# A change to a kernel

A Trainium2 kernel in Tile for eight cores. Each change is traced through the code before it is run; then its result is given, and at the end why.

## The inputs

From the reference program:

~~~python
D_MODEL = 1024
BATCH = 1
SEQ = 256
DEPTH = 1
CHUNK = 64
N_META = 16
POOL_WIDTH = 512
POOL_WINDOWS = (2, 4, 8, 16)
POOL_GROUPS = len(POOL_WINDOWS)
POOL_GROUP_DIM = POOL_WIDTH // POOL_GROUPS
POOL_OUT_DIM = D_MODEL // POOL_GROUPS
CONV_WIDTH = 512
CONV_KERNEL = 31
N_BRANCHES = 2
IN_COLS = POOL_WIDTH + 2 * CONV_WIDTH + N_BRANCHES * D_MODEL
N_EXPERTS = 32
TOP_K = 4
D_EXPERT = D_MODEL
SWIGLU_LIMIT = 7.0
SWIGLU_ALPHA = 1.702
MOE_BLOCK = 256
RMS_EPS = 1e-5
LN_EPS = 1e-5
kernel_name = "hybrid_pool_conformerconv_moe_block"
_drawn_inputs = setup_float32
def setup_float32(seed: int = 0) -> dict:
    key = jax.random.key(0)
    ks = jax.random.split(key, 24)
    f32 = jnp.float32
    n = lambda k, s, sc: jax.random.normal(k, s, f32) * sc
    L_ = DEPTH
    return {
        "x": n(ks[0], (BATCH, SEQ, D_MODEL), 1.0),
        "meta_tokens": n(ks[1], (N_META, D_MODEL), 1.0),
        "norm_mix_g": 1.0 + n(ks[2], (L_, D_MODEL), 0.05),
        "w_in": n(ks[3], (L_, D_MODEL, IN_COLS), D_MODEL ** -0.5),
        "b_in": n(ks[4], (L_, IN_COLS), 0.02),
        "w_pool_grp": n(ks[5], (L_, POOL_GROUPS, POOL_GROUP_DIM, POOL_OUT_DIM), POOL_GROUP_DIM ** -0.5),
        "pool_scale": 1.0 + n(ks[6], (L_, D_MODEL), 0.1),
        "w_dwconv": n(ks[7], (L_, CONV_KERNEL, CONV_WIDTH), CONV_KERNEL ** -0.5),
        "b_dwconv": n(ks[8], (L_, CONV_WIDTH), 0.02),
        "conv_ln_g": 1.0 + n(ks[9], (L_, CONV_WIDTH), 0.05),
        "conv_ln_b": n(ks[10], (L_, CONV_WIDTH), 0.02),
        "w_pw2": n(ks[11], (L_, CONV_WIDTH, D_MODEL), CONV_WIDTH ** -0.5),
        "b_pw2": n(ks[12], (L_, D_MODEL), 0.02),
        "w_out": n(ks[13], (L_, D_MODEL, D_MODEL), D_MODEL ** -0.5),
        "norm_ffn_g": 1.0 + n(ks[14], (L_, D_MODEL), 0.05),
        "router_w": n(ks[15], (L_, D_MODEL, N_EXPERTS), D_MODEL ** -0.5),
        "router_b": n(ks[16], (L_, N_EXPERTS), 0.01),
        "w_gate_up": n(ks[17], (L_, N_EXPERTS, D_MODEL, 2 * D_EXPERT), D_MODEL ** -0.5),
        "b_gate_up": n(ks[18], (L_, N_EXPERTS, 2 * D_EXPERT), 0.02),
        "w_down": n(ks[19], (L_, N_EXPERTS, D_EXPERT, D_MODEL), D_EXPERT ** -0.5),
        "b_down": n(ks[20], (L_, N_EXPERTS, D_MODEL), 0.02),
        "norm_final_g": 1.0 + n(ks[21], (D_MODEL,), 0.05),
    }
def setup_float32(seed=0):
    import zlib
    import numpy as np
    out = dict(_drawn_inputs(seed))
    spreads = {}
    factors = {'b_gate_up': 5.768, 'b_down': 6.568}
    for name, (base, spread) in spreads.items():
        noise = np.random.default_rng([zlib.crc32(name.encode()), seed]).standard_normal(out[name].shape)
        drawn = base * np.exp(spread * noise) if base else spread * noise
        out[name] = __import__('jax').numpy.asarray(drawn.astype(out[name].dtype))
    for name, factor in factors.items():
        out[name] = (out[name] * factor).astype(out[name].dtype)
    return out
def setup_inputs():
    return {k: jnp.asarray(v).astype(jnp.bfloat16) for k, v in setup_float32(0).items()}
~~~

## The kernel

This version passes the check below. Parts that the changes do not touch are left out, as marked.

~~~python
import concourse.bass as bass
from concourse import mybir
from concourse.libnrt import PhysicalAddress, get_dma_mask_from_physical, logical_to_physical_core_id
BF = mybir.dt.bfloat16
F32 = mybir.dt.float32
HF = mybir.dt.float16
ALU = mybir.AluOpType
ACT = mybir.ActivationFunctionType
AX = mybir.AxisListType
C8 = ("core_a", "core_b", "hbm")
RG = [list(range(8))]
D = 1024
NM = 16
L = 272
NE = 4
CAP = 64
EPS = 1e-5
def input_shard_spec():
    return {
        "w_pool_grp": (None, ("core_a", "core_b"), None, "hbm"),
        "pool_scale": (None, C8),
        "w_dwconv": (None, None, C8),
# ... lines 23 to 31 left out
def kernel(tc, ins, outs):
    nc = tc.nc
    out = outs[0]
    def sync_dep(later, earlier, why):
        tc.add_manual_dep(
            later.ins, earlier.ins.name,
            mybir.DependencyInfo(mybir.DependencyClass.Sync, mybir.DependencyReason.DATA),
            reason=why)
    def after(later, earlier):
        tc.add_manual_dep(
            later.ins, earlier.ins.name,
            mybir.DependencyInfo(mybir.DependencyClass.NoSync, mybir.DependencyReason.DATA),
            reason="issue order")
    def later(engine, first):
        class Later:
            def __getattr__(self, name):
                def call(*args, **kw):
                    i_ = getattr(engine, name)(*args, **kw)
                    after(i_, first)
                    return i_
                return call
        return Later()
    import contextlib
    with contextlib.ExitStack() as st:
        cst = st.enter_context(tc.tile_pool(name="cst", bufs=1))
        wp = st.enter_context(tc.tile_pool(name="wp", bufs=2))
        wpc = st.enter_context(tc.tile_pool(name="wpc", bufs=1))
        est = contextlib.ExitStack()
        sb = est.enter_context(tc.tile_pool(name="sb", bufs=1))
        c_all = cst.tile([128, 8, 128], HF, name="c_all")
        mixed_r = sb.tile([128, 256], HF, name="mixed_r")
        recv1 = cst.tile([128, 1024], HF, name="recv1")
        gates = sb.tile([128, 3, 256], HF, name="gates")
        pool_r = sb.tile([64, 256], HF, name="pool_r")
        hn_all = cst.tile([128, 8, 256], HF, name="hn_all")
        g_all = cst.tile([128, 2, 32], F32, name="g_all")
        recv2 = cst.tile([128, 2048], HF, name="recv2")
        o_all = cst.tile([128, 8, 131], F32, name="o_all")
        ones = cst.tile([128, 128], BF, name="ones")
        nc.vector.memset(ones[:], 1.0)
        ident = cst.tile([128, 128], BF, name="ident")
        nc.gpsimd.affine_select(ident[:], ones[:], pattern=[[-1, 128]], base=0, channel_multiplier=1,
                                compare_op=ALU.is_equal, fill=0.0)
        identh = cst.tile([128, 128], HF, name="identh")
        nc.vector.tensor_copy(identh[:], ident[:])
        tri = cst.tile([128, 128], BF, name="tri")
        nc.gpsimd.affine_select(tri[:], ones[:], pattern=[[1, 128]], base=0, channel_multiplier=-1,
                                compare_op=ALU.is_gt, fill=0.0)
        iota1 = cst.tile([128, CAP], F32, name="iota1")
        nc.gpsimd.iota(iota1[:], pattern=[[1, CAP]], base=1, channel_multiplier=0,
                       allow_small_or_imprecise_dtypes=True)
        nhalf = cst.tile([128, 4], F32, name="nhalf")
        nc.vector.memset(nhalf[:], -0.5)
        eps1 = cst.tile([128, 1], F32, name="eps1")
        nc.vector.memset(eps1[:], EPS)
        warm = cst.tile([128, 4], F32, name="warm")
        nc.scalar.activation(warm[:], nhalf[:], ACT.Sigmoid)
        wgu = ins["w_gate_up"]
        wdn = ins["w_down"]
        gu_t, dn_t = [], []
        AHEAD = 12
        sent = []
        def paced(n, **kw):
            i_ = nc.sync.dma_start(**kw)
            at = sent[-1][1] if sent else 0
            done = [j for j, end in sent if end <= at - AHEAD]
            if done:
                sync_dep(i_, done[-1], "pace")
            sent.append((i_, at + n))
        def load_gu(e, pool, ks=range(8)):
            if len(gu_t) == e:
                gu_t.append([])
            for k in ks:
                if k % 2 == 0:
                    t_ = pool.tile([128, 2, 2048], BF, name=f"gu{k}", tag=f"gu{k}")
                    gu_t[e] += [t_[:, 0], t_[:, 1]]
                for h in (slice(0, 1024), slice(1024, 2048)) if e or k else (slice(0, 2048),):
                    paced(4 if e or k else 8, out=gu_t[e][k][:, h], in_=wgu[0, e, k * 128:(k + 1) * 128, h])
        def load_dn(e, pool, pairs=False):
            d_l = []
            for k in range(4):
                if pairs:
                    if k % 2 == 0:
                        t2 = pool.tile([128, 2, 2, 1024], BF, name=f"dnp{k // 2}", tag=f"dnp{k // 2}")
                    t_ = t2[:, k % 2]
                else:
                    t_ = pool.tile([128, 2048], BF, name=f"dn{k}", tag=f"dn{k}")
                    t_ = t_[:].rearrange("p (a n) -> p a n", a=2 if e < NE - 1 else 8)
                d_l.append(t_)
                if e < NE - 1:
                    for a in range(2):
                        paced(4, out=t_[:, a], in_=wdn[0, e, (2 * k + a) * 128:(2 * k + a + 1) * 128, :])
                else:
                    src = wdn[0, e, :, k * 256:(k + 1) * 256].rearrange("(a p) n -> p a n", p=128)
                    for a, b in ((0, 4), (4, 7), (7, 8)) if k == 3 else ((0, 4), (4, 8)):
                        paced(b - a, out=t_[:, a:b], in_=src[:, a:b])
            dn_t.append(d_l)
        xt = [sb.tile([128, D], BF, name=f"x{i}") for i in range(2)]
        xm = sb.tile([NM, D], BF, name="xm", tag="xm")
        w_in = sb.tile([128, 8, 448], BF, name="w_in")
        wi = ins["w_in"][0].rearrange("(k p) n -> p k n", p=128)
        rows = sb.tile([64, 128], BF, name="rows")
        b5 = sb.tile([1, 448], BF, name="b5")
        nc.sync.dma_start(out=xt[0][:], in_=ins["x"][0, 0:128, :])
        nc.sync.dma_start(out=xt[1][:], in_=ins["x"][0, 128:256, :])
        nc.sync.dma_start(out=xm[:], in_=ins["meta_tokens"][:, :])
        load_gu(0, wp, [0])
        pid = nc.sync.partition_id()
        gate0 = (pid // 2) * 256 + (pid % 2) * 1024 + 1536
        nc.sync.dma_start(out=w_in[:, :, 64:128], in_=wi[:, :, bass.ds(512 + pid * 64, 64)])
        nc.sync.dma_start(out=w_in[:, :, 128:192], in_=wi[:, :, bass.ds(1024 + pid * 64, 64)])
        nc.sync.dma_start(out=w_in[:, :, 0:64], in_=wi[:, :, bass.ds(pid * 64, 64)])
        nc.sync.dma_start(out=w_in[:, :, 192:448], in_=wi[:, :, bass.ds(gate0, 256)])
        nc.vector.memset(rows[:], 0.0)
        nc.scalar.dma_start(out=rows[0:8, :], in_=ins["norm_mix_g"][0].rearrange("(r c) -> r c", c=128))
        nc.gpsimd.dma_start(out=rows[32:47, :], in_=ins["w_dwconv"][0, 0:30, :].rearrange("(r two) c -> r (two c)", two=2))
        nc.gpsimd.dma_start(out=rows[47:48, 0:64], in_=ins["w_dwconv"][0, 30:31, :])
        bi = ins["b_in"]
        nc.sync.dma_start(out=b5[:, 0:192].rearrange("o (a c) -> o a c", a=3),
                          in_=bi[:, 0:1536].rearrange("o (a c) -> o a c", a=3)[:, :, bass.ds(pid * 64, 64)])
        nc.sync.dma_start(out=b5[:, 192:448], in_=bi[:, bass.ds(gate0, 256)])
        nc.gpsimd.dma_start(out=rows[16:17, :], in_=ins["pool_scale"][:, :])
        nc.gpsimd.dma_start(out=rows[17:18, :], in_=ins["b_pw2"][:, :])
        nc.gpsimd.dma_start(out=rows[8:16, :], in_=ins["norm_ffn_g"][0].rearrange("(r c) -> r c", c=128))
        bdw = sb.tile([1, 64], BF, name="bdw")
        nc.gpsimd.dma_start(out=bdw[:], in_=ins["b_dwconv"][:, :])
        w_pool = sb.tile([64, 2, 128], BF, name="w_pool")
        nc.gpsimd.dma_start(out=w_pool[:], in_=ins["w_pool_grp"][0, 0].rearrange("(h p) n -> p h n", h=2))
        load_gu(0, wp, range(1, 8))
        load_dn(0, wp)
# ... lines 162 to 164 left out
        ident2 = sb.tile([128, 64], BF, name="ident2")
        nc.vector.tensor_tensor(ident2[:], ident[:, 0:64], ident[:, 64:128], op=ALU.add)
        vpid = nc.vector.partition_id()
        with tc.collective(replica_groups=RG, shared_outs=[c_all[:], gates[:], pool_r[:], mixed_r[:], recv1[:], hn_all[:], g_all[:], recv2[:], o_all[:]],
                           sems=15) as cc:
            s_c, s_r1, s_hn, s_g, s_f0, s_f2, s_f3, s_o0, s_o2, s_o3, s_ga, s_po, s_mx, s_f4, s_o4 = cc.sems
            with tc.psum_pool(name="psA", bufs=8) as pp:
                def bank(dt=F32):
                    n = 512 if dt == F32 else 1024
                    return pp.tile([128, n], dt, name="bank", tag="bank")
                pr_ps = bank(BF)
                nc.tensor.transpose(pr_ps[:, 0:64], rows[:], ident[0:64, 0:64])
                cols = cst.tile([128, 64], F32, name="cols")
                nc.vector.tensor_copy(cols[:], pr_ps[:, 0:64])
                g_mix = lambda k: cols[:, k:k + 1]
                g_ffn = lambda k: cols[:, 8 + k:9 + k]
                onel = sb.tile([1, L], BF, name="onel")
                nc.vector.memset(onel[:], 1.0)
                ss = sb.tile([128, 3], F32, name="ss")
                nc.vector.memset(ss[:], 1.0)
                junk = sb.tile([128, D], BF, name="junk", tag="tA0")
                junk2 = sb.tile([128, D], BF, name="junk2", tag="tA1")
                nc.scalar.activation(junk[:], xt[0][:], ACT.Square, accum_out=ss[:, 0:1])
                nc.vector.scalar_tensor_tensor(out=junk2[:], in0=xt[1][:], scalar=1.0, in1=xt[1][:], op0=ALU.mult,
                                               op1=ALU.mult, accum_out=ss[:, 1:2])
                junk3 = sb.tile([NM, D], BF, name="junk3", tag="tC")
                nc.scalar.activation(junk3[:], xm[:], ACT.Square, accum_out=ss[0:NM, 2:3])
                rs = sb.tile([128, 3], F32, name="rs")
                nc.vector.tensor_scalar(rs[:], ss[:], 1.0 / D, EPS, op0=ALU.mult, op1=ALU.add)
                pow_i = nc.gpsimd.tensor_tensor(rs[:], rs[:], nhalf[:, 0:3], op=ALU.pow)
                wdiag = sb.tile([128, 16, 64], BF, name="wdiag")
                wd_i = nc.gpsimd.tensor_tensor(
                    wdiag[:], ident2[:].unsqueeze(1).to_broadcast([128, 16, 64]),
                    cols[:, 32:48].unsqueeze(2).to_broadcast([128, 16, 64]), op=ALU.mult)
                after(wd_i, pow_i)
                def pool_dma(**kw):
                    after(nc.gpsimd.dma_start(**kw), wd_i)
                w_pw2 = sb.tile([128, 4, 128], BF, name="w_pw2")
                pool_dma(out=w_pw2[:], in_=ins["w_pw2"][0].rearrange("(p k) n -> p k n", k=4))
                lnr = sb.tile([1, 1024], BF, name="lnr")
                gfr = sb.tile([1, 1024], BF, name="gfr", tag="xm")
                pool_dma(out=lnr[:, 0:512], in_=ins["conv_ln_g"][:, :])
                pool_dma(out=lnr[:, 512:1024], in_=ins["conv_ln_b"][:, :])
                pool_dma(out=gfr[:], in_=ins["norm_ffn_g"][:, :])
                w_out = sb.tile([128, 2, 512], BF, name="w_out")
                pool_dma(out=w_out[:], in_=ins["w_out"][0].rearrange("(h p) n -> p h n", h=2))
                rw = sb.tile([128, 8, 32], BF, name="rw")
                pool_dma(out=rw[:], in_=ins["router_w"][0].rearrange("(p k) n -> p k n", k=8))
                rb = sb.tile([1, 32], BF, name="rb")
                pool_dma(out=rb[:], in_=ins["router_b"][:, :])
                bgu = cst.tile([9, NE, 2, 128], BF, name="bgu")
                for gi in range(2):
                    nc.vector.memset(bgu[:, :, gi, :], float(gi))
                pool_dma(out=bgu[0:8], in_=ins["b_gate_up"][0].rearrange("e (g m p) -> m e g p", g=2, p=128))
                e8 = cst.tile([9, 8, 64], BF, name="e8")
                nc.vector.memset(e8[:], 1.0)
                xs = [sb.tile([128, D], HF, name=f"xs{i}", tag=f"tA{i}") for i in range(2)]
                xsm = sb.tile([NM, D], HF, name="xsm", tag="tC")
                nc.vector.tensor_scalar(xs[0][:], xt[0][:], rs[:, 0:1], None, op0=ALU.mult)
                nc.vector.tensor_scalar(xsm[:], xm[:], rs[0:NM, 2:3], None, op0=ALU.mult)
                xs_i = nc.vector.tensor_scalar(xs[1][:], xt[1][:], rs[:, 1:2], None, op0=ALU.mult)
                vector = later(nc.vector, xs_i)
                xT = sb.tile([128, 8, L], HF, name="xT", tag="tD")
                for k in range(8):
                    tp = bank(HF)
                    ks = slice(k * 128, (k + 1) * 128)
                    nc.tensor.transpose(tp[:, 0:NM], xsm[:, ks], identh[0:NM, 0:NM])
                    nc.tensor.transpose(tp[:, NM:NM + 128], xs[0][:, ks], identh[:])
                    nc.tensor.transpose(tp[:, NM + 128:L], xs[1][:, ks], identh[:])
                    if k % 2:
                        nc.scalar.activation(xT[:, k, :], tp[:, 0:L], ACT.Copy, scale=g_mix(k))
                    else:
                        nc.vector.tensor_scalar(xT[:, k, :], tp[:, 0:L], g_mix(k), None, op0=ALU.mult)
                def proj(c0, t0, n=128):
                    ps = bank()
                    nc.tensor.matmul(ps[0:n, 0:L - t0], b5[:, c0:c0 + n], onel[:, t0:L], start=True, stop=False)
                    for k in range(8):
                        nc.tensor.matmul(ps[0:n, 0:L - t0], w_in[:, k, c0:c0 + n], xT[:, k, t0:L],
                                         start=False, stop=k == 7)
                    return ps
                ps_vg = proj(64, 0)
                a2 = sb.tile([128, 288], HF, name="a2")
                nc.vector.memset(a2[:], 0.0)
                sg = sb.tile([128, L], F32, name="sg", tag="sg")
# ... lines 249 to 251 left out
                ptab = cst.tile([128, 8, 4], F32, name="ptab")
# ... lines 253 to 255 left out
                pcoef = cst.tile([128, 4], F32, name="pcoef")
                vpar = vpid % 2
                w_pool2 = sb.tile([64, 2, 128], BF, name="w_pool2")
# ... lines 259 to 261 left out
                for t in range(2):
                    o_ = c_ps[:, t * 64:(t + 1) * 64]
                    nc.tensor.matmul(o_, ones[0:1, :], bdw[:], start=True, stop=False)
                    for pr in range(16):
                        k0 = 2 * pr + t * 128
                        nc.tensor.matmul(o_, a2[:, k0:k0 + 128], wdiag[:, pr, :], start=False, stop=pr == 15)
                c_sb = sb.tile([128, 128], HF, name="c_sb")
# ... lines 269 to 272 left out
                for h in range(2):
                    nc.scalar.activation(gates[:, h, :], proj(192 + h * 128, NM)[:, 0:256], ACT.Sigmoid)
                u = sb.tile([64, L], F32, name="u", tag="u")
                nc.vector.tensor_copy(u[:], ps_u[0:64, 0:L])
                win = [u]
                for i, w in enumerate((1, 2, 4, 8)):
                    s_ = sb.tile([64, L], F32, name=f"win{i}", tag="win", bufs=3)
                    lo = 2 * w - 1
                    nc.vector.tensor_tensor(s_[:, lo:L], win[-1][:, lo:L], win[-1][:, lo - w:L - w], op=ALU.add)
                    win.append(s_)
                dacc = u
                for g in range(4):
                    n_ = sb.tile([64, 256], HF if g == 3 else F32, name=f"dacc{g}", tag="dacc", bufs=2)
                    nc.vector.scalar_tensor_tensor(out=n_[:], in0=win[g + 1][:, NM:L], scalar=pcoef[0:64, g:g + 1],
                                                   in1=u[:, NM:L] if g == 0 else dacc[:], op0=ALU.mult,
                                                   op1=ALU.subtract if g == 0 else ALU.add)
                    dacc = n_
                def to_peer(*moves):
                    for arm in tc.SwitchCoreId([mybir.EngineType.Pool], n=128):
                        peer = logical_to_physical_core_id(arm.logical ^ 1, 0, trn_type="TRN2")
                        to = PhysicalAddress.from_phys(peer)
                        mask = get_dma_mask_from_physical(arm.pa.phys, peer)
                        assert mask == 0xffff
                        for dst, src, sem in moves:
                            cc.remote_dma(dst, src[arm.logical % 2], remote_sem=sem, pid=to.pnc, routing_id=to.rid,
                                          dma_engine_mask=mask)
                    for dst, src, sem in moves:
                        cc.wait_inc(sem, 16, acquire=[dst])
                to_peer((gates[:, 2, :], (gates[:, 1, :], gates[:, 0, :]), s_ga), (pool_r[:], [dacc[:]] * 2, s_po))
                def pool_dma1(**kw):
                    after(nc.gpsimd.dma_start(**kw), e1)
                bdn = cst.tile([NE, D], BF, name="bdn")
                pool_dma1(out=bdn[:], in_=ins["b_down"][0])
                gfin = sb.tile([4, 256], BF, name="gfin")
                pool_dma1(out=gfin[:, 0:128], in_=ins["norm_final_g"][0:512].rearrange("(s f) -> s f", s=4))
                pool_dma1(out=gfin[:, 128:256].rearrange("s (q f) -> s q f", q=2),
                         in_=ins["norm_final_g"][512:1024].rearrange("(q s f) -> s q f", q=2, s=4))
                nc_e8 = nc.gpsimd.affine_select(e8[0:8], e8[0:8], pattern=[[-1, 8], [0, 64]], base=0,
                                                channel_multiplier=1, compare_op=ALU.is_equal, fill=0.0)
                q4 = cst.tile([4, 4, 32], BF, name="q4")
                nc_q4 = nc.gpsimd.affine_select(q4[:], ones[0:4, :].rearrange("a (b c) -> a b c", b=4), pattern=[[-1, 4], [0, 32]], base=0,
                                        channel_multiplier=1, compare_op=ALU.is_equal, fill=0.0)
                after(nc_e8, e1)
                after(nc_q4, e1)
                q4t = cst.tile([4, 2, 4, 16], BF, name="q4t")
                q4t_i = nc.gpsimd.affine_select(q4t[:], ones[0:4, :].rearrange("a (t b c) -> a t b c", t=2, b=4),
                                                pattern=[[0, 2], [-1, 4], [0, 16]], base=0,
                                                channel_multiplier=1, compare_op=ALU.is_equal, fill=0.0)
                after(q4t_i, e1)
                sel = cst.tile([128, 2, 32], HF, name="sel")
                vector.memset(sel[:], 0.0)
                for t in range(2):
                    with nc.allow_low_precision("0/1 sums"):
                        vector.tensor_reduce(out=sel[:, t, t * 16:(t + 1) * 16],
                                                in_=ident[:].rearrange("p (r j) -> p j r", r=8), axis=AX.X, op=ALU.add)
                oddm = sb.tile([128, 2], F32, name="oddm")
                vector.tensor_reduce(out=oddm[:], in_=ident[:].rearrange("p (a h j) -> p h a j", a=4, h=2), axis=AX.XY, op=ALU.add)
                selh = sb.tile([128, 2, 2, 32], HF, name="selh")
                for h in range(2):
                    vector.tensor_scalar(selh[:, h], sel[:], oddm[:, h:h + 1], None, op0=ALU.mult)
                identf = cst.tile([128, 128], F32, name="identf")
                vector.tensor_copy(identf[:], ident[:])
                sel3 = cst.tile([128, 2, 2, 32], F32, name="sel3")
# ... lines 336 to 339 left out
                m4 = sb.tile([128, 128], F32, name="m4")
                id32 = sb.tile([128, 32], F32, name="id32")
# ... lines 342 to 344 left out
                selx = sb.tile([128, 2, 32], BF, name="selx")
# ... lines 346 to 348 left out
                rw32 = sb.tile([128, 8, 32], F32, name="rw32")
                rw_i = nc.gpsimd.tensor_copy(rw32[:], rw[:])
                after(rw_i, e1)
                w_out2 = sb.tile([128, 2, 512], BF, name="w_out2", tag="tD")
# ... lines 353 to 362 left out
                lnf = sb.tile([128, 16], F32, name="lnf")
                lnf_i = nc.scalar.copy(lnf[:], ln_ps[:, 0:16])
                after(nc.scalar.activation(warm[:], nhalf[:], ACT.Silu), lnf_i)
                st6 = sb.tile([128, 2, 6], F32, name="st6")
                mv = sb.tile([128, 2, 2], F32, name="mv")
                cn = sb.tile([128, 2, 512], HF, name="cn", tag="tA0")
                lrs = sb.tile([128, 2], F32, name="lrs")
                cview = c_all[:].rearrange("p r (t c) -> p t r c", t=2)
                ccop = sb.tile([128, 2, 512], HF, name="ccop", tag="tA1")
# ... lines 372 to 380 left out
                sl = sb.tile([128, 4, 256], HF, name="sl", tag="tC")
# ... lines 382 to 391 left out
                m1 = sb.tile([128, 256], F32, name="m1")
                nc.vector.scalar_tensor_tensor(out=m1[:].unsqueeze(1), in0=ya_ps[:, 0:256].unsqueeze(1), scalar=cols[:, 16:17],
                                               in1=gates[:, bass.ds(2 * vpar, 1), :], op0=ALU.mult, op1=ALU.mult)
                m2 = sb.tile([128, 256], F32, name="m2", tag="sg")
                nc.vector.scalar_tensor_tensor(out=m2[:].unsqueeze(1), in0=yb_ps[:, 0:256].unsqueeze(1), scalar=cols[:, 17:18],
                                               in1=gates[:, bass.ds(2 - vpar, 1), :], op0=ALU.add, op1=ALU.mult)
                mixed = sb.tile([128, 256], HF, name="mixed")
                nc.vector.tensor_tensor(mixed[:], m1[:], m2[:], op=ALU.add)
                to_peer((mixed_r[:], [mixed[:]] * 2, s_mx))
                part1 = sb.tile([128, 1024], HF, name="part1", tag="tC")
# ... lines 402 to 414 left out
                gfb = cst.tile([128, 256], F32, name="gfb")
# ... lines 416 to 418 left out
                rbb = sb.tile([32, 32], F32, name="rbb")
# ... lines 420 to 443 left out
                hq = cst.tile([128, 256], F32, name="hq")
                nc.vector.tensor_copy(hq[:], hq_ps[:, 0:256])
                ssq = sb.tile([128, 1], F32, name="ssq")
                hjunk = sb.tile([128, 256], BF, name="hjunk")
                nc.scalar.activation(hjunk[:], hq_ps[:, 0:256], ACT.Square, accum_out=ssq[:])
                hgT = sb.tile([128, 8, 32], F32, name="hgT", tag="u")
# ... lines 450 to 453 left out
                hrs = sb.tile([128, 1], F32, name="hrs")
                nc.vector.tensor_scalar(hrs[:], sm_ps[:, 0:1], 1.0 / D, EPS, op0=ALU.mult, op1=ALU.add)
                nc.gpsimd.tensor_tensor(hrs[:], hrs[:], nhalf[:, 0:1], op=ALU.pow)
                hnq = sb.tile([128, 256], HF, name="hnq")
# ... lines 458 to 464 left out
                lg = sb.tile([32, 32], F32, name="lg")
                nc.vector.scalar_tensor_tensor(out=lg[:], in0=lg_ps[0:32, 0:32], scalar=hrs[0:32, :], in1=rbb[:],
                                               op0=ALU.mult, op1=ALU.add)
                m8 = sb.tile([32, 8], F32, name="m8")
                nc.vector.max(out=m8[:], in_=lg[:])
                nm = sb.tile([32, 1], F32, name="nm")
                nc.vector.tensor_scalar(nm[:], m8[:, 0:1], -1.0, None, op0=ALU.mult)
                ex = sb.tile([32, 32], F32, name="ex")
                nc.scalar.activation(ex[:], lg[:], ACT.Exp, bias=nm[:])
                exm = sb.tile([32, 32], F32, name="exm")
                es = sb.tile([32, 1], F32, name="es")
# ... lines 476 to 478 left out
                gt = sb.tile([32, 32], F32, name="gt")
# ... lines 480 to 484 left out
            wp3 = st.enter_context(tc.tile_pool(name="wp3", bufs=1, reuse_waits="tile"))
            lt = st.enter_context(tc.tile_pool(name="lt", bufs=1, reuse_waits="tile"))
# ... lines 487 to 489 left out
            with tc.psum_pool(name="acc", bufs=1) as pacc, tc.psum_pool(name="pf", bufs=1) as pf, \
                    tc.psum_pool(name="psB", bufs=3) as pp:
                def bank(dt=F32):
                    n = 512 if dt == F32 else 1024
                    return pp.tile([128, n], dt, name="bankB", tag="bankB")
                g4 = lt.tile([128, 2, 4], F32, name="g4")
                nc.vector.tensor_copy(g4[:], g_all[:, :, bass.ds(vpid * 4, 4)])
                g4b = lt.tile([128, 2, 4], BF, name="g4b")
                nc.vector.tensor_copy(g4b[:], g4[:])
                mk = lt.tile([128, 2, 4], BF, name="mk")
# ... lines 500 to 504 left out
                pos = lt.tile([128, 8], F32, name="pos")
                nc.vector.scalar_tensor_tensor(out=pos[:], in0=rk_ps[:, 0:8], scalar=1.0,
                                               in1=mk[:].rearrange("p t e -> p (t e)"), op0=ALU.add, op1=ALU.mult)
                S = lt.tile([128, 8, CAP], HF, name="S")
                nc.vector.tensor_tensor(S[:], iota1[:].unsqueeze(1).to_broadcast([128, 8, CAP]),
                                        pos[:].unsqueeze(2).to_broadcast([128, 8, CAP]), op=ALU.is_equal)
                xg = lt.tile([128, 8, NE * CAP], HF, name="xg")
# ... lines 512 to 522 left out
                sgT = lt.tile([128, NE, 2, 128], HF, name="sgT")
                for t in range(2):
                    Sg = lt.tile([128, NE, 2, CAP], HF, name=f"Sg{t}")
# ... lines 526 to 535 left out
                cntf = lt.tile([1, 8], F32, name="cntf")
                nc.vector.tensor_copy(cntf[:, 0:4], rk_ps[0:1, 8:12])
                nc.vector.tensor_reduce(out=cntf[:, 4:5], in_=rk_ps[0:1, 8:12], axis=AX.X, op=ALU.max)
                cnt_i = lt.tile([1, 8], mybir.dt.int32, name="cnt_i")
                nc.vector.tensor_copy(cnt_i[:, 0:5], cntf[:, 0:5])
                cnt = nc.values_load(cnt_i[0:1, 4:5], min_val=0, max_val=256)
                g4T = lt.tile([4, 2, 128], BF, name="g4T")
# ... lines 543 to 546 left out
                acc = [[pacc.tile([128, 512], F32, name=f"acc{t}{h}") for h in range(2)] for t in range(2)]
# ... lines 548 to 551 left out
                def act(pg, pu, sfx, last=False):
                    n = 1 if sfx else 2
                    ga = lt.tile([128, 512], HF, name="ga" + sfx, bufs=n)
                    nc.vector.tensor_scalar(ga[:], pg[:], 7.0, None, op0=ALU.min)
                    sg_ = lt.tile([128, 512], HF, name="sgm" + sfx, bufs=n)
# ... lines 557 to 559 left out
                    up = lt.tile([128, 512], HF, name="up" + sfx, bufs=n)
                    nc.vector.tensor_scalar(up[:], pu[:], 8.0, -6.0, op0=ALU.min, op1=ALU.max)
                    nc.vector.tensor_tensor(ga[:], up[:], ga[:], op=ALU.mult)
                    av = lt.tile([128, 8, CAP], HF, name="av" + sfx, bufs=n)
# ... lines 564 to 582 left out
                def down(av, dw, sfx=""):
                    py = bank()
                    for k in range(8):
                        for h in range(2):
                            nc.tensor.matmul(py[h * 64:(h + 1) * 64, :], av[:, k, :],
                                             dw[k // 2][:, k % 2, :].rearrange("p (q h f) -> p q h f", h=2,
                                                                                               f=128)[:, :, h, :],
                                             start=k == 0, stop=k == 7, tile_position=(0, h * 64), skip_group_check=True)
                    ysb = lt.tile([128, 512], HF, name="ysb" + sfx, bufs=1 if sfx else 2)
                    nc.scalar.copy(ysb[:], py[:])
                    return ysb
                def combine(sc, ysb):
                    for t in range(2):
                        for h in range(2):
                            nc.tensor.matmul(acc[t][h][:], sc(t)[h * 64:(h + 1) * 64, :],
                                             ysb[h * 64:(h + 1) * 64, :], start=False, stop=False,
                                             tile_position=(h * 64, 0), skip_group_check=True)
                def down_q(c, av, py, k0=0, ks=8, kn=None):
# ... lines 601 to 607 left out
                    yq = lt.tile([128, 128], HF, name="yq", bufs=2)
# ... lines 609 to 613 left out
                def combine_q(c, yq):
                    for t in range(2):
                        for h in range(2):
                            nc.tensor.matmul(acc[t][h][:, c * 128:(c + 1) * 128], sgT[h * 64:(h + 1) * 64, NE - 1, t, :],
                                             yq[h * 64:(h + 1) * 64, :], start=False, stop=True,
                                             tile_position=(h * 64, 0), skip_group_check=True)
                fgu_ = wp.tile([128, 2, 2048], BF, name="gu0", tag="gu0")
                fgu = [fgu_[:, k] for k in range(2)]
                fdn = [wp.tile([128, 2048], BF, name=f"dn{k}", tag=f"dn{k}") for k in range(4)]
                def overflow():
                    with tc.If(cnt > CAP, preferred_fallthrough_block=False), tc.For_i(0, NE, 1) as e:
                        pe = lt.tile([128, 2], F32, name="pe")
                        nc.vector.tensor_copy(pe[:].unsqueeze(2), pos[:].rearrange("p (t e) -> p t e", t=2)[:, :, bass.ds(e, 1)])
                        ge = lt.tile([128, 2], F32, name="ge")
                        nc.vector.tensor_copy(ge[:].unsqueeze(2), g4[:, :, bass.ds(e, 1)])
                        be = lt.tile([9, 2, 128], BF, name="be")
                        nc.vector.tensor_copy(be[:], bgu[:, bass.ds(e, 1)].rearrange("m a g p -> m (a g) p"))
                        ce = nc.values_load(cnt_i[0:1, bass.ds(e, 1)], min_val=0, max_val=256)
                        with tc.For_i(CAP, ce, CAP):
                            nc.vector.tensor_scalar(pe[:], pe[:], -float(CAP), None, op0=ALU.add)
                            So = lt.tile([128, 2, CAP], HF, name="So")
                            nc.vector.tensor_tensor(So[:], iota1[:].unsqueeze(1).to_broadcast([128, 2, CAP]),
                                                    pe[:].unsqueeze(2).to_broadcast([128, 2, CAP]), op=ALU.is_equal)
                            Sgo = lt.tile([128, 2, 2, CAP], HF, name="Sgo")
# ... lines 638 to 646 left out
                            xo = lt.tile([128, 8, CAP], HF, name="xo")
# ... lines 648 to 653 left out
                            sgo = lt.tile([128, 2, 128], HF, name="sgo")
# ... lines 655 to 659 left out
                            with tc.For_i(0, 8, 2) as k:
                                xk = lt.tile([128, 2, CAP], HF, name="xk")
# ... lines 662 to 678 left out
                f_a = pf.tile([128, 512], F32, name="f_a")
                PC = ((0, 512, 0), (512, 256, 65), (768, 256, 98))
                fjunk = lt.tile([128, 128], BF, name="fjunk")
                oq = lt.tile([128, 131], F32, name="oq")
                def residual(p, ps):
                    c0, n, _ = PC[p]
                    for s in range(4):
                        q, o = divmod(c0 + s * n // 4, 256)
                        nc.tensor.matmul(ps[s * 32:(s + 1) * 32, 0:n // 4], identf[:, q * 32:(q + 1) * 32],
                                         hq[:, o:o + n // 4], start=True, stop=False, tile_position=(0, s * 32),
                                         skip_group_check=True)
                def sum_f(p, ps):
                    c0, n, _ = PC[p]
                    for t in range(2):
                        for s in range(4):
                            q, o = divmod(c0 + s * n // 4, 256)
                            o += q * 512 + t * 256
                            nc.tensor.matmul(ps[s * 32:(s + 1) * 32, 0:n // 4], sel[:, t, :], recv2[:, o:o + n // 4],
                                             start=False, stop=t == 1, tile_position=(0, s * 32), skip_group_check=True)
                def send_o(p, ps_sq, ps_g, sem):
                    c0, n, o = PC[p]
                    w = n // 4
                    nc.scalar.activation(fjunk[:, 0:w], ps_sq[:, 0:w], ACT.Square, accum_out=oq[:, o + w // 2:o + w // 2 + 1])
                    nc.vector.tensor_tensor(oq[:, o:o + w // 2].bitcast(BF), ps_g[:, 0:w], gfb[:, c0 // 4:c0 // 4 + w],
                                            op=ALU.mult)
                    r = slice(o, o + w // 2 + 1)
                    return cc.remote_dma_broadcast_einops(o_all[:, :, r], oq[:, r], remote_sem=sem,
                                                          repeat="R (i j) f -> S (R j) i f", sizes={"j": 16})
                def residual3(ps):
                    for t in range(2):
                        for s in range(4):
                            nc.tensor.matmul(ps[t * 64 + (s // 2) * 32:t * 64 + (s // 2) * 32 + 32, 0:64], sel3[:, t, s % 2, :],
                                             hq[:, s * 64:(s + 1) * 64], start=s % 2 == 0, stop=False,
                                             tile_position=(0, t * 64 + (s // 2) * 32), skip_group_check=True)
                def sum_f3(t, ps):
                    for s in (0, 2, 1, 3):
                        o = 1536 + t * 256 + s * 64
                        nc.tensor.matmul(ps[t * 64 + (s // 2) * 32:t * 64 + (s // 2) * 32 + 32, 0:64], sel[:, s % 2, :],
                                         recv2[:, o:o + 64], start=False, stop=s % 2 == 1,
                                         tile_position=(0, t * 64 + (s // 2) * 32), skip_group_check=True)
                def send_o3(t, ps_sq, ps_g, sem):
                    p = slice(t * 64, (t + 1) * 64)
                    nc.scalar.activation(fjunk[p, 0:64], ps_sq[p, 0:64], ACT.Square, accum_out=oq[p, 130:131])
                    nc.vector.tensor_tensor(oq[p, 98:130].bitcast(BF), ps_g[p, 0:64], gfb[p, 192:256], op=ALU.mult)
                    return cc.remote_dma_broadcast_einops(o_all[:, t * 4:(t + 1) * 4, 98:131], oq[p, 98:131], remote_sem=sem,
                                                          repeat="R (i j) f -> S (R j) i f", sizes={"j": 16})
                def send_f(qs, sem):
                    r = slice(qs[0] * 512, (qs[-1] + 1) * 512)
                    return cc.remote_dma_broadcast_einops(
                        recv2[:, r], part2[:, qs[0]:qs[-1] + 1].rearrange("p q t f -> p (q t f)"), remote_sem=sem,
                        rearrange="R (S j) f -> S (R j) f")
                def send_f3(t, sem):
                    o = 1536 + t * 256
                    return cc.remote_dma_broadcast_einops(recv2[:, o:o + 256], part2[:, 3, t], remote_sem=sem,
                                                          rearrange="R (S j) f -> S (R j) f")
                def evac(c0, c1, ts=(0, 1)):
                    for t in ts:
                        for h, cp in ((0, nc.vector.tensor_copy), (1, nc.scalar.copy)):
                            cp(part2[:, c0:c1, t, h * 128:(h + 1) * 128],
                               acc[t][h][:, c0 * 128:c1 * 128].rearrange("p (q f) -> p q f", f=128))
                def keep_warm(n):
                    for _ in range(n):
                        nc.tensor.matmul(f_a[:, 256:512], identh[:], xg[:, 0, :], start=False, stop=True,
                                         skip_group_check=True)
                with tc.manual_schedule(engines={mybir.EngineType.PE}):
                    residual(0, f_a)
                    g = [gate_up(e) for e in range(NE)]
                    run = lambda e: [v for v in g[e]][-1]
                    av0 = run(0)
                    av1 = run(1)
                    y0 = down(av0, dn_t[0])
                    av2 = run(2)
                    combine(lambda t: sgT[:, 0, t, :], y0)
                    y1 = down(av1, dn_t[1])
                    overflow()
                    combine(lambda t: sgT[:, 1, t, :], y1)
                    next(g[3])
                    y2 = down(av2, dn_t[2])
                    av3 = next(g[3])
                    combine(lambda t: sgT[:, 2, t, :], y2)
                    keep_warm(6)
                    part2 = lt.tile([128, 4, 2, 256], HF, name="part2")
                    ps = bank(HF)
                    nc.tensor.transpose(ps[0:64, 0:128], av3[:, 7, :], identh[:])
                    avT = lt.tile([64, 128], HF, name="avT")
                    nc.vector.tensor_copy(avT[:], ps[0:64, 0:128])
# ... lines 765 to 773 left out
                    avS = lt.tile([128, 256], HF, name="avS")
                    nc.vector.tensor_copy(avS[:], ps[:, 0:256])
                    f_b = bank()
                    residual(1, f_b)
                    y2 = down_q(2, av3, bank())
                    py = bank()
# ... lines 780 to 784 left out
                    for t in range(2):
                        for h in range(2):
                            nc.tensor.matmul(acc[t][h][:, 384:512], avS[:, t * 128:(t + 1) * 128],
                                             dn_t[NE - 1][3][:, 7, h * 128:(h + 1) * 128], start=False, stop=False,
                                             skip_group_check=True)
# ... lines 790 to 792 left out
                        evac(3, 4, (t,))
                        inc3.append(send_f3(t, sem))
                    cc.wait_inc(s_f0, inc0, acquire=[recv2[:, 0:1024]])
                    sum_f(0, f_a)
                    inco0 = send_o(0, f_a, f_a, s_o0)
                    f_c, f_d = acc[0]
                    residual3(f_c)
                    residual3(f_d)
                    cc.wait_inc(s_f2, inc2, acquire=[recv2[:, 1024:1536]])
                    sum_f(1, f_b)
                    inco2 = send_o(1, f_b, f_b, s_o2)
                    inco3 = []
                    for t, sf, so in ((0, s_f3, s_o3), (1, s_f4, s_o4)):
                        cc.wait_inc(sf, inc3[t], acquire=[recv2[:, 1536 + t * 256:1792 + t * 256]])
                        sum_f3(t, f_c)
                        sum_f3(t, f_d)
                        inco3.append(send_o3(t, f_c, f_d, so))
                cc.wait_inc(s_o0, inco0, acquire=[o_all[:, :, 0:65]])
                cc.wait_inc(s_o2, inco2, acquire=[o_all[:, :, 65:98]])
                for t, so in ((0, s_o3), (1, s_o4)):
                    cc.wait_inc(so, inco3[t], acquire=[o_all[:, t * 4:(t + 1) * 4, 98:131]])
                ssp = lt.tile([128, 2], F32, name="ssp")
                nc.vector.tensor_reduce(out=ssp[:], in_=o_all[:, :, 64:98:33].rearrange("p (s t) k -> p t s k", t=2),
                                        axis=AX.XY, op=ALU.add)
                nc.vector.tensor_scalar(ssp[:], ssp[:], 1.0 / D, EPS, op0=ALU.mult, op1=ALU.add)
                oo = lt.tile([128, 2, 4, 256], BF, name="oo", tag="xg")
                ov = out[0].rearrange("(t p) d -> p t d", t=2)
                ob = o_all[:].bitcast(BF)
                ob01 = ob.rearrange("p (s t) f -> p t s f", t=2)
                for t in range(2):
                    sst = lt.tile([128, 1], F32, name=f"sst{t}")
                    nc.vector.tensor_reduce(out=sst[:], in_=o_all[:, t * 4:(t + 1) * 4, 130], axis=AX.X, op=ALU.add)
                    nc.scalar.activation(sst[:], sst[:], ACT.Sqrt, scale=1.0 / D, bias=ssp[:, t:t + 1])
                    nc.vector.reciprocal(sst[:], sst[:])
                    nc.vector.tensor_scalar(oo[:, t, 0:2].rearrange("p q (s f) -> p (q s) f", s=2), ob01[:, t, :, 0:128],
                                            sst[:], None, op0=ALU.mult)
                    nc.scalar.activation(oo[:, t, 2].rearrange("p (s f) -> p s f", s=4), ob01[:, t, :, 130:194], ACT.Copy,
                                         scale=sst[:])
                    if t == 0:
                        nc.sync.dma_start(out=ov[:, t, 0:512], in_=oo[:, t, 0:2].rearrange("p q f -> p (q f)"))
                    nc.vector.tensor_scalar(oo[:, t, 3].rearrange("p (s f) -> p s f", s=4),
                                            ob[:, t * 4:(t + 1) * 4, 196:260], sst[:], None, op0=ALU.mult)
                    q = 0 if t else 2
                    nc.sync.dma_start(out=ov[:, t, q * 256:1024], in_=oo[:, t, q:4].rearrange("p q f -> p (q f)"))
~~~

## The check

Each version is built for the chip and then run in the instruction-level simulator with its race detector on. The run must end, and the outputs must be finite and agree with the reference within bounds. A version can fail by a data race, a semaphore race, a deadlock, NaN or inf, wrong values, a read of memory that it has not written, or a refusal by the build. The simulator fills memory that was never written with NaN and refuses most reads of bytes that still belong to an earlier tile. Tile gives a tile its slot at its first write; tiles of one tag take their slots in the order in which the code first writes them, while other ready work may be reordered; a deadlock over slots is found when the kernel is built.

## Change 1, to the kernel above

~~~diff
--- before.py
+++ after.py
@@ -131,6 +131,7 @@
         w_in = sb.tile([128, 8, 448], BF, name="w_in")
         wi = ins["w_in"][0].rearrange("(k p) n -> p k n", p=128)
         rows = sb.tile([64, 128], BF, name="rows")
+        rows0 = sb.tile([8, 128], BF, name="rows0")
         b5 = sb.tile([1, 448], BF, name="b5")
         nc.sync.dma_start(out=xt[0][:], in_=ins["x"][0, 0:128, :])
         nc.sync.dma_start(out=xt[1][:], in_=ins["x"][0, 128:256, :])
@@ -143,7 +144,7 @@
         nc.sync.dma_start(out=w_in[:, :, 0:64], in_=wi[:, :, bass.ds(pid * 64, 64)])
         nc.sync.dma_start(out=w_in[:, :, 192:448], in_=wi[:, :, bass.ds(gate0, 256)])
         nc.vector.memset(rows[:], 0.0)
-        nc.scalar.dma_start(out=rows[0:8, :], in_=ins["norm_mix_g"][0].rearrange("(r c) -> r c", c=128))
+        nc.scalar.dma_start(out=rows0[:], in_=ins["norm_mix_g"][0].rearrange("(r c) -> r c", c=128))
         nc.gpsimd.dma_start(out=rows[32:47, :], in_=ins["w_dwconv"][0, 0:30, :].rearrange("(r two) c -> r (two c)", two=2))
         nc.gpsimd.dma_start(out=rows[47:48, 0:64], in_=ins["w_dwconv"][0, 30:31, :])
         bi = ins["b_in"]
@@ -172,12 +173,18 @@
                 def bank(dt=F32):
                     n = 512 if dt == F32 else 1024
                     return pp.tile([128, n], dt, name="bank", tag="bank")
+                cols = cst.tile([128, 64], F32, name="cols")
+                cols0 = sb.tile([128, 8], F32, name="cols0")
                 pr_ps = bank(BF)
-                nc.tensor.transpose(pr_ps[:, 0:64], rows[:], ident[0:64, 0:64])
-                cols = cst.tile([128, 64], F32, name="cols")
-                nc.vector.tensor_copy(cols[:], pr_ps[:, 0:64])
-                g_mix = lambda k: cols[:, k:k + 1]
+                pr_i = nc.tensor.transpose(pr_ps[:, 0:8], rows0[:], ident[0:8, 0:8])
+                nc.vector.tensor_copy(cols0[:], pr_ps[:, 0:8])
+                g_mix = lambda k: cols0[:, k:k + 1]
                 g_ffn = lambda k: cols[:, 8 + k:9 + k]
+                wm_ps = bank()
+                for _ in range(36):
+                    i_ = nc.tensor.matmul(wm_ps[:, 0:128], ident[:], ones[:], start=True, stop=True)
+                    after(i_, pr_i)
+                    pr_i = i_
                 onel = sb.tile([1, L], BF, name="onel")
                 nc.vector.memset(onel[:], 1.0)
                 ss = sb.tile([128, 3], F32, name="ss")
@@ -231,6 +238,10 @@
                     nc.tensor.transpose(tp[:, 0:NM], xsm[:, ks], identh[0:NM, 0:NM])
                     nc.tensor.transpose(tp[:, NM:NM + 128], xs[0][:, ks], identh[:])
                     nc.tensor.transpose(tp[:, NM + 128:L], xs[1][:, ks], identh[:])
+                    if k == 1:
+                        pr_ps = bank(BF)
+                        nc.tensor.transpose(pr_ps[:, 0:64], rows[:], ident[0:64, 0:64])
+                        nc.vector.tensor_copy(cols[:, 8:64], pr_ps[:, 8:64])
                     if k % 2:
                         nc.scalar.activation(xT[:, k, :], tp[:, 0:L], ACT.Copy, scale=g_mix(k))
                     else:
@@ -796,11 +807,14 @@
                     sum_f(0, f_a)
                     inco0 = send_o(0, f_a, f_a, s_o0)
                     f_c, f_d = acc[0]
+                    f_e = acc[1][0]
                     residual3(f_c)
-                    residual3(f_d)
+                    residual(1, f_e)
                     cc.wait_inc(s_f2, inc2, acquire=[recv2[:, 1024:1536]])
                     sum_f(1, f_b)
-                    inco2 = send_o(1, f_b, f_b, s_o2)
+                    sum_f(1, f_e)
+                    residual3(f_d)
+                    inco2 = send_o(1, f_b, f_e, s_o2)
                     inco3 = []
                     for t, sf, so in ((0, s_f3, s_o3), (1, s_f4, s_o4)):
                         cc.wait_inc(sf, inc3[t], acquire=[recv2[:, 1536 + t * 256:1792 + t * 256]])
@@ -814,14 +828,15 @@
                 ssp = lt.tile([128, 2], F32, name="ssp")
                 nc.vector.tensor_reduce(out=ssp[:], in_=o_all[:, :, 64:98:33].rearrange("p (s t) k -> p t s k", t=2),
                                         axis=AX.XY, op=ALU.add)
-                nc.vector.tensor_scalar(ssp[:], ssp[:], 1.0 / D, EPS, op0=ALU.mult, op1=ALU.add)
+                ssp_i = nc.vector.tensor_scalar(ssp[:], ssp[:], 1.0 / D, EPS, op0=ALU.mult, op1=ALU.add)
                 oo = lt.tile([128, 2, 4, 256], BF, name="oo", tag="xg")
                 ov = out[0].rearrange("(t p) d -> p t d", t=2)
                 ob = o_all[:].bitcast(BF)
                 ob01 = ob.rearrange("p (s t) f -> p t s f", t=2)
                 for t in range(2):
                     sst = lt.tile([128, 1], F32, name=f"sst{t}")
-                    nc.vector.tensor_reduce(out=sst[:], in_=o_all[:, t * 4:(t + 1) * 4, 130], axis=AX.X, op=ALU.add)
+                    sst_i = nc.vector.tensor_reduce(out=sst[:], in_=o_all[:, t * 4:(t + 1) * 4, 130], axis=AX.X, op=ALU.add)
+                    after(sst_i, ssp_i)
                     nc.scalar.activation(sst[:], sst[:], ACT.Sqrt, scale=1.0 / D, bias=ssp[:, t:t + 1])
                     nc.vector.reciprocal(sst[:], sst[:])
                     nc.vector.tensor_scalar(oo[:, t, 0:2].rearrange("p q (s f) -> p (q s) f", s=2), ob01[:, t, :, 0:128],
~~~

### Trace

1. The hunks, in order.
 - Hunk 1 adds `rows0`, [8,128] BF in `sb`, 256 bytes per partition.
 - Hunk 2 points the `norm_mix_g` load at `rows0[:]` instead of `rows[0:8, :]`.
 - Hunk 3 allocates `cols` and the new `cols0` ([128,8] F32), transposes `rows0` into `pr_ps[:, 0:8]`, copies that to `cols0`, moves `g_mix` to `cols0`, and adds 36 matmuls into a new bank `wm_ps`. It removes the early transpose of `rows` and the early `tensor_copy(cols[:], pr_ps[:, 0:64])`.
 - Hunk 4 puts a transpose of `rows` and a copy into `cols[:, 8:64]` inside the `xT` loop at `k == 1`.
 - Hunk 5 names `f_e = acc[1][0]`, adds `residual(1, f_e)` and `sum_f(1, f_e)`, moves `residual3(f_d)`, and gives `send_o` `f_b` and `f_e`.
 - Hunk 6 adds an order edge from `ssp_i` to each `sst_i`.

2. `rows0`: does its writer cover what is read? The DMA's source rearranges 1024 values as "(r c) -> r c" with c=128, so 8 rows of 128, and the destination `rows0[:]` is all of [8,128]. The transpose takes `rows0[:]` with `ident[0:8, 0:8]`, giving [128,8] in BF, the dtype of `bank(BF)`. `ident` is written by the `affine_select` well above. The copy fills `cols0[:, 0:8]`, and `g_mix(k)` for k = 0, 4, 7 reads columns 0, 4, 7. All are written.

3. `rows` without its first 8 rows: is anything uninitialised? `nc.vector.memset(rows[:], 0.0)` covers all 64 rows, so rows 0 to 7 hold zeros. The late transpose contracts over finite values, and its columns 0 to 7 are not copied. That is closed by the memset.

4. The 36 warm-up matmuls. Operands are `ident[:]` and `ones[:]`, both [128,128] BF in SBUF; the output is 128 fp32 columns of one bank. Trip 1 is ordered after the transpose, trip 18 after trip 17, trip 36 after trip 35, all on one engine and all backwards in program order, so no cycle comes from these edges. Nothing reads `wm_ps`. The pool has 8 slots under tag "bank": `pr_ps` takes one, `wm_ps` one, then `tp` for k=0 and k=1, then the late `pr_ps`. That is five first writes before any slot has to return. No stall.

5. `cols`: who writes it, and who reads it first in code order? The only printed write is now `nc.vector.tensor_copy(cols[:, 8:64], pr_ps[:, 8:64])`, within `if k == 1:` of the loop that fills `xT`. Earlier in the code, untouched by the diff, stands `wd_i = nc.gpsimd.tensor_tensor(wdiag[:], ident2[:]..., cols[:, 32:48].unsqueeze(2)..., op=ALU.mult)`. It comes straight after `pow_i` and before `w_pw2`, `xs` and the `xT` loop. Could the diff have moved it? The hunk offsets answer: hunk 3 ends with offset 7, and hunk 4 begins at old line 231, new line 238, also offset 7. Nothing between them changed, and `wd_i` lies there.

6. Could the ordering still come out right by dependency? Dependencies are recorded per traced instruction from the tile's access history. When `wd_i` is traced, `cols` has no write, so there is no read-after-write edge to attach. Its edges are on `ident2`, `ones`-derived data and the manual `after(wd_i, pow_i)`. The later copy into `cols` sees an earlier reader of columns 32:48, so the edge it gets is write-after-read: the copy must follow `wd_i`. So the order is fixed the wrong way round. Reordering of ready work cannot help.

7. Could some hidden line write columns 32 to 47 first? The tile `cols` is created in hunk 3, and everything from there to `wd_i` is printed: `cols0`, `onel`, `ss`, the squares, `rs`, `pow_i`, `wdiag`. None of them writes `cols`. The left-out lines 162 to 164 precede its creation. So `wd_i` reads 16 fp32 columns of a tile with no writer, which in memory are unwritten bytes filled with NaN. Were the read let through, `wdiag` would be NaN and feed all 32 depthwise matmuls on `a2`.

8. The other readers of `cols`: `g_ffn` is first printed as a definition only, and `cols[:, 16:17]` and `cols[:, 17:18]` are read at `m1` and `m2`, after the loop. Those come after the late write.

9. Hunk 5: `f_e` is `acc[1][0]`. Its last reader is the `evac(3, 4, (t,))` for t=1, traced earlier, so `residual(1, f_e)` waits on that read. `residual` starts with `start=True` in each of the four 32-partition quadrants, columns 0 to 63; `sum_f(1, f_e)` adds there for t=0 and t=1. One group per quadrant is open at a time. `send_o` then has ScalarE read `f_b` and VectorE read `f_e`, two different banks; the Trainium skill's PSUM page raises a collision only for one bank and quadrant. `residual3(f_d)` still precedes the first `sum_f3(t, f_d)`. Semaphore counts do not change: one `send_o` per `s_o2`.

10. Hunk 6: `sst_i` follows `ssp_i` on VectorE, and `ssp_i` is traced earlier and does not depend on `sst`. No cycle.

11. Weighing. Steps 2 to 4, 9 and 10 show nothing wrong. Steps 5 to 7 show a certain fault: `wd_i` reads `cols[:, 32:48]` ahead of the tile's only write, on every schedule. The read itself is met before any NaN could travel to an output, so the forecast is a read of never-written memory. A refusal at build time for a tile with no slot is a lesser possibility.

Verdict before the run: it reads memory that it has not written, or goes out of bounds (chance of passing: 3 in 100).

### Result

The version read memory that it had not written, or went out of bounds.

~~~text
concourse.bass_interp.WorkerFailure: Worker process crashed during simulation: 1 (exit code 1), 2 (exit code 1), 3 (exit code 1), 4 (exit code 1), 5 (exit code 1), 6 (exit code 1), 7 (exit code 1), 8 (exit code 1)
Worker 1 raised RuntimeError: Attempt to read data for sbuf tensor cols_253 (id: 53) accessed memory that's uninitialized
(The other workers' errors are in this exception's `raised`, and on stderr.)
~~~

## Trying a fix

Steps 5 to 7 found it: the uninitialized sbuf tensor `cols_253` is `cols`, read by `wd_i` at columns 32:48. The repair must trace the `rows` transpose and copy before `wd_i`. Moving `wd_i` down instead would break the `pool_dma` edges that name it.

~~~diff
--- before.py
+++ after.py
@@ -200,4 +200,7 @@
                 nc.vector.tensor_scalar(rs[:], ss[:], 1.0 / D, EPS, op0=ALU.mult, op1=ALU.add)
                 pow_i = nc.gpsimd.tensor_tensor(rs[:], rs[:], nhalf[:, 0:3], op=ALU.pow)
+                pr_ps = bank(BF)
+                nc.tensor.transpose(pr_ps[:, 0:64], rows[:], ident[0:64, 0:64])
+                nc.vector.tensor_copy(cols[:, 8:64], pr_ps[:, 8:64])
                 wdiag = sb.tile([128, 16, 64], BF, name="wdiag")
                 wd_i = nc.gpsimd.tensor_tensor(
@@ -239,8 +242,4 @@
                     nc.tensor.transpose(tp[:, NM:NM + 128], xs[0][:, ks], identh[:])
                     nc.tensor.transpose(tp[:, NM + 128:L], xs[1][:, ks], identh[:])
-                    if k == 1:
-                        pr_ps = bank(BF)
-                        nc.tensor.transpose(pr_ps[:, 0:64], rows[:], ident[0:64, 0:64])
-                        nc.vector.tensor_copy(cols[:, 8:64], pr_ps[:, 8:64])
                     if k % 2:
                         nc.scalar.activation(xT[:, k, :], tp[:, 0:L], ACT.Copy, scale=g_mix(k))
~~~

The copy now writes columns 8 to 63 before `wd_i` is traced, so `wd_i` gets a read-after-write edge on 32:48. Columns 0 to 7 stay unwritten, and every printed reader of them goes through `cols0`. No tile is added, and `pr_ps`, `wm_ps` and the second `pr_ps` leave five of eight banks. The remaining risks are a left-out reader of columns 0 to 7 and a fault in hunk 5 that the early stop hid. Chance of passing: 88 in 100.

The patched version passed the check.

The run confirms that `cols[:, 8:64]` is now written before `wd_i` reads it, and that hunks 5 and 6 pass within the whole; no run tested them alone, and the patched version was not run on a chip. The patch cures the fault. It gives up the late place of the `rows` transpose at `k == 1`. Moving `wd_i` and the `pool_dma` calls tied to it below the `xT` loop would be another place to mend.

## Why change 1 failed

The deciding rule is that Tile derives dependencies from the access history in trace order: a read waits only for writes traced before it. It comes from the code's order, and the runs agree with it. Before the change, `nc.vector.tensor_copy(cols[:], pr_ps[:, 0:64])` stood ahead of every reader.

A chip would be harmed as well: nothing makes Pool wait for the copy, so `wdiag` can be built from whatever those SBUF bytes held, and the depthwise convolution is then wrong (not run).

The trace in hindsight. Step 5 decided it, with step 6 showing that the dependency runs the wrong way. Step 7 holds: what its list omits, such as `g_ffn` and the warm-up matmuls, does not write `cols`. Step 8 holds as well: no call of `g_ffn` is printed, and the left-out lines that could hold one all come after the loop. The first result settles that the read reaches the simulator and is not refused by the build. Step 9 was not tested by that run; the patched version passes with both hunks in it, which agrees with steps 9 and 10.

To carry over. When a change moves a write of a tile to a later place in the code, list every reader of the bytes it writes between the old place and the new one, since Tile orders a read only after writes traced before it.
